# A change to a kernel

A Trainium2 kernel in Tile for eight cores. Each change is traced through the code before it is run; then its result is given, and at the end why.

## The inputs

From the reference program:

~~~python
D_MODEL = 2048
BATCH = 1
SEQ = 256
DEPTH = 2
GRID_W = 64
CTX_LEN = 256
N_MIXERS = 2
EPS = 1e-6
RWKV_HEAD = 64
RWKV_HEADS = D_MODEL // RWKV_HEAD
RWKV_LORA = max(32, int(round(1.8 * D_MODEL ** 0.5 / 32)) * 32)
RWKV_GN_EPS = 64e-5
N_SHIFT_TARGETS = 6
RET_HEADS = 8
RET_QK_HEAD = D_MODEL // RET_HEADS
RET_V_DIM = 2 * D_MODEL
RET_V_HEAD = RET_V_DIM // RET_HEADS
RET_IN_DIM = 2 * D_MODEL + 2 * RET_V_DIM
RET_CHUNK = 64
ROPE_BASE = 10000.0
N_RWKV_LAYERS = (DEPTH + N_MIXERS - 1) // N_MIXERS
N_RET_LAYERS = DEPTH // N_MIXERS
kernel_name = "hybrid_rwkv7_retention_dit_trunk"
F32 = jnp.float32
_first_inputs = setup_float32
~~~

The reference program's inputs, by name, type and shape, before any split over the cores:

~~~text
x: bfloat16 [1, 256, 2048]
c: bfloat16 [1, 2048]
ctx: bfloat16 [1, 256, 2048]
c_ctx: bfloat16 [2048]
ada_w: bfloat16 [2, 2048, 6144]
ada_b: bfloat16 [2, 6144]
norm_g: bfloat16 [2, 2048]
rk_mix: bfloat16 [1, 6, 2048]
rk_w_in: bfloat16 [1, 4, 2048, 2048]
rk_w0: bfloat16 [1, 2, 2048]
rk_w1: bfloat16 [1, 2, 2048, 96]
rk_w2: bfloat16 [1, 2, 96, 2048]
rk_a0: bfloat16 [1, 2, 2048]
rk_a1: bfloat16 [1, 2, 2048, 96]
rk_a2: bfloat16 [1, 2, 96, 2048]
rk_k_k: bfloat16 [1, 2048]
rk_k_a: bfloat16 [1, 2048]
rk_r_k: bfloat16 [1, 32, 64]
rk_ln_g: bfloat16 [1, 2048]
rk_ln_b: bfloat16 [1, 2048]
rk_w_out: bfloat16 [1, 2048, 2048]
rt_w_in: bfloat16 [1, 2048, 12288]
rt_decay_logit: bfloat16 [1, 2, 8]
rt_gn_g: bfloat16 [1, 4096]
rt_w_out: bfloat16 [1, 4096, 2048]
final_g: bfloat16 [2048]
~~~

## The kernel

This version passes the check below. Parts that the changes do not touch are left out, as marked.

~~~python
import contextlib
import math
import numpy as np
from concourse import mybir
import concourse.bass as bass
BF = mybir.dt.bfloat16
F16 = mybir.dt.float16
F32 = mybir.dt.float32
AF = mybir.ActivationFunctionType
OP = mybir.AluOpType
AX = mybir.AxisListType
P = 128
C8 = ("core_a", "core_b", "hbm")
GRP = [list(range(8))]
def input_shard_spec():
    return {
        "rk_w_in": (None, None, None, C8),
        "rk_w0": (None, None, C8),
        "rk_w2": (None, None, None, C8),
        "rk_a0": (None, None, C8),
        "rk_a2": (None, None, None, C8),
        "rk_k_k": (None, C8),
# ... lines 23 to 34 left out
    same = (s // 64) == (t // 64)
# ... lines 36 to 59 left out
def kernel(tc, ins, outs):
    nc = tc.nc
    V, S, PL, T = nc.vector, nc.scalar, nc.gpsimd, nc.tensor
    out = outs[0]
    early, late = _consts()
    CW = early.shape[1]
# ... lines 66 to 68 left out
    flip = [0]
    def evac(o, i):
        flip[0] ^= 1
        if flip[0]:
            V.tensor_copy(o, i)
        else:
            S.copy(o, i)
    def bcl(ap, n):
        return ap.unsqueeze(len(ap.shape)).to_broadcast(list(ap.shape) + [n])
    sb = tc.alloc_tile_pool(name="sb", bufs=1)
    pp = tc.alloc_tile_pool(name="pp", bufs=1, space=bass.MemoryType.PSUM)
    dp = sb
    def psA():
        return pp.tile([P, 512], F32, tag="pa", bufs=3, name="psa")
    def psB():
        return pp.tile([P, 512], F32, tag="pb", bufs=5, name="psb")
    def psBh(dt):
        return pp.tile([P, 1024], dt, tag="pb", bufs=5, name="psbh")
    def psX():
        return psB()
    def w4(shape, dt=BF):
        return sb.tile(shape, dt, tag="w4", bufs=8, name="w4")
    def q4(shape, dt):
        return sb.tile(shape, dt, tag="q4", bufs=6, name="q4")
    clk = [0.0]
    def mm_(out_, **k):
        clk[0] += 0.016 + 0.47e-3 * math.prod(out_.shape[1:])
        return tc.keep_in_program_order(T.matmul(out_, **k))
    def tp_(out_, *a):
        clk[0] += 0.016 + 0.47e-3 * math.prod(out_.shape[1:])
        return tc.keep_in_program_order(T.transpose(out_, *a))
    flags, held = {}, {}
    CAP = {"pre": 1, "st2": 1, "T": 2}
    def setf(f, lat=0.0):
        flags[f] = clk[0] + lat
    def unlock(l):
        held[l] -= 1
    def run(*gens):
        live = [[g_, 0.0, None] for g_ in gens]
        while live:
            pick, best = None, None
            for st in live:
                c_ = st[2]
                if c_ is None:
                    t_ = st[1]
                elif c_[0] == "w":
                    if c_[1] not in flags:
                        continue
                    t_ = max(st[1], flags[c_[1]])
                else:
                    if held.get(c_[1], 0) >= CAP[c_[1]]:
                        continue
                    t_ = st[1]
                if t_ <= clk[0]:
                    pick = st
                    break
                if best is None or t_ < best[0]:
                    best = (t_, st)
            if pick is None:
                assert best is not None, "streams are stuck"
                clk[0], pick = best
            if pick[2] is not None and pick[2][0] == "l":
                held[pick[2][1]] = held.get(pick[2][1], 0) + 1
            pick[2] = None
            r_ = next(pick[0], "end")
            if r_ == "end":
                live = [st for st in live if st is not pick]
            elif isinstance(r_, tuple):
                pick[2] = r_
            else:
                pick[1] = clk[0] + (r_ or 0.0)
    def ac_(*a, **k):
        return tc.keep_in_program_order(S.activation(*a, **k))
    def pl_tt(*a, **k):
        return tc.keep_in_program_order(PL.tensor_tensor(*a, **k))
    def pl_ts(*a, **k):
        return tc.keep_in_program_order(PL.tensor_scalar(*a, **k))
    idb = sb.tile([P, P], BF, name="idb")
    PL.memset(idb[:], 1.0)
    PL.affine_select(out=idb[:], in_=idb[:], pattern=[[1, P]], compare_op=OP.is_equal, fill=0.0, base=0, channel_multiplier=-1)
    idh = sb.tile([P, P], F16, name="idh")
    V.tensor_copy(idh[:], idb[:])
    ones = sb.tile([P, P], BF, name="ones")
    PL.memset(ones[:], 1.0)
    xt = []
    def load_x(i):
        t = w4([P, 2048])
        src = ins["ctx"][0] if i < 2 else ins["x"][0]
        nc.sync.dma_start(out=t[:], in_=src[(i % 2) * P : (i % 2 + 1) * P, :])
        xt.append(t)
    rowsA = sb.tile([P, P], BF, tag="rowsA", bufs=1, name="rowsA")
    rowsB = sb.tile([P, P], BF, name="rowsB")
# ... lines 161 to 166 left out
    lgr = sb.tile([P, 2], BF, name="lgr")
# ... lines 168 to 176 left out
    def load_ada(l, th):
        ws = []
        for h in range(2):
            w = w4([P, 8, 256])
            nc.sync.dma_start(
                out=w[:], in_=ins["ada_w"][l].rearrange("(k p) n -> p k n", p=P)[:, 8 * h : 8 * h + 8, bass.ds(pid * 256 + th * 2048, 256)]
            )
            ws.append(w)
        return ws
# ... lines 186 to 190 left out
    cst = sb.tile([P, CW], F16, name="cst")
    o = [0]
    def take(n):
        a = cst[:, o[0] : o[0] + n]
        o[0] += n
        return a
    LE, LT, GT, GE = take(P), take(P), take(P), take(P)
    CIND = take(2)
    MASKF, MASKR = take(P), take(P)
    LVL = [take(64) for _ in range(6)]
    I64 = take(64)
    CNT = take(6)
    eps = {}
    for v_ in (1e-6, 64e-5, 0.0):
        t_ = sb.tile([P, 1], F32, name=f"eps{len(eps)}")
        PL.memset(t_[:], v_)
        eps[v_] = t_
    def prsqrt(o_, t, mul, add):
        n_ = t.shape[0]
        S.activation(o_, t, AF.Sqrt, scale=mul, bias=eps[add][0:n_])
        V.reciprocal(o_, o_)
    lx = sb.tile([P, 2], F32, name="lx")
    lgs = sb.tile([P, 2], F32, name="lgs")
    lneg = sb.tile([P, 2], F32, name="lneg")
    l256 = sb.tile([P, 2], F32, name="l256")
    ldum = sb.tile([P, 1], F32, name="ldum")
# ... lines 217 to 223 left out
    colA = sb.tile([P, P], F32, name="colA")
    colB = sb.tile([P, P], F32, name="colB")
    def mkcol(rows, col):
        ps = psBh(BF)
        tp_(ps[:, 0:P], rows[:], idb[:])
        V.tensor_copy(col[:], ps[:, 0:P])
    mkcol(rowsA, colA)
    lora = sb.tile([97, 4, 2, 256], F16, tag="lora", bufs=1, name="lora")
    PL.memset(lora[96:97], 1.0)
    silc = sb.tile([P, 16, 2], F16, name="silc")
# ... lines 234 to 238 left out
    adao = sb.tile([P, 12, 2], F32, name="adao")
    ada0 = sb.tile([P, 8, 4, 2], F32, name="ada0")
    ada1 = sb.tile([P, 8, 8, 2], F32, name="ada1")
    def ada_mm(keys):
        for l, th in keys:
            w = adaw[l, th]
            ps = psB()
            for t2 in range(2):
                for kt in range(16):
                    mm_(ps[:, t2 * 2 : t2 * 2 + 2], lhsT=w[kt // 8][:, kt % 8, t2 * P : (t2 + 1) * P], rhs=silc[:, kt, :], start=(kt == 0), stop=(kt == 15))
            i0 = (l * 3 + th) * 2
            V.tensor_tensor(
                adao[:, i0 : i0 + 2, :], ps[:, 0:4].rearrange("p (t v) -> p t v", v=2), bcl(colB[:, 64 + i0 // 2 : 71 + i0 // 2 : 6], 2), op=OP.add
            )
    stack0 = contextlib.ExitStack()
    cc0 = stack0.enter_context(tc.collective(replica_groups=GRP, shared_outs=[ada0[:], lora[0:96], ada1[:]], sems=3))
    hT = sb.tile([P, 16, 512], F16, tag="hT", bufs=1, name="hT")
    ssq = sb.tile([P, 4], F32, name="ssq")
    dgs = sb.tile([P, 4, P], F16, tag="be", bufs=2, name="dgs")
    ssq2 = sb.tile([P, 4, 2], F32, name="ssq2")
    def xstat(n):
        jk = q4([P, 2048], F16)
        ac_(jk[:, 0:1024], xt[n][:, 0:1024], AF.Square, accum_out=ssq2[:, n, 0:1])
        jj = V.scalar_tensor_tensor(jk[:, 1024:2048], xt[n][:, 1024:2048], 1.0, xt[n][:, 1024:2048], op0=OP.mult, op1=OP.mult, accum_out=ssq2[:, n, 1:2])
        tc.keep_in_program_order(jj)
        V.tensor_tensor(ssq[:, n : n + 1], ssq2[:, n, 0:1], ssq2[:, n, 1:2], op=OP.add)
    def mk_gs(nm, g_col, shift, scale):
        G = sb.tile([P, 16, 2], F32, name="Gm" + nm)
        Sh = sb.tile([P, 16, 2], F32, name="Sh" + nm)
        pin = tc.keep_in_program_order if nm == "0" else (lambda i_: i_)
        pin(V.tensor_scalar(G[:].rearrange("p (r t) v -> p r t v", t=2), scale, 1.0, None, op0=OP.add))
        pin(V.tensor_tensor(G[:], G[:], bcl(g_col, 2), op=OP.mult))
        pin(V.tensor_copy(Sh[:].rearrange("p (r t) v -> p r t v", t=2), shift))
        return G, Sh
    def xdiag(n):
        ac_(ssq[:, n : n + 1], ssq[:, n : n + 1], AF.Sqrt, scale=1.0 / 2048, bias=eps[1e-6][:])
        V.reciprocal(ssq[:, n : n + 1], ssq[:, n : n + 1])
        V.tensor_scalar(dgs[:, n, :], idh[:], ssq[:, n : n + 1], None, op0=OP.mult)
    def xtrans(g, k2):
        ps = psB()
        for i in range(2):
            kt = k2 * 2 + i
            for n in range(2):
                mm_(ps[:, (i * 2 + n) * P : (i * 2 + n + 1) * P], lhsT=xt[g * 2 + n][:, kt * P : (kt + 1) * P], rhs=dgs[:, g * 2 + n, :], start=True, stop=True)
        evac(hT[:, 2 * k2 : 2 * k2 + 2, g * 256 : (g + 1) * 256], ps[:].rearrange("p (k t) -> p k t", k=2))
    def bcast0(sem, o_, i_, rep_):
        inc = cc0.remote_dma_broadcast_einops(o_, i_, remote_sem=cc0.sems[sem], repeat=rep_)
        return inc
    xstat(0)
# ... lines 288 to 299 left out
    def load_win(j, ws=None):
        win[j] = []
        for h in range(2):
            w = ws[h] if ws else w4([P, 8, 256])
            nc.sync.dma_start(out=w[:], in_=ins["rk_w_in"][0, j].rearrange("(k p) n -> p k n", p=P)[:, 8 * h : 8 * h + 8, :])
            win[j].append(w)
# ... lines 306 to 315 left out
    lt0 = sb.tile([P, 512], F16, name="lt0")
    nc.sync.dma_start(out=lt0[:], in_=cdram2[:, 0:512])
    bc = sb.tile([P, 5, 256], BF, name="bc")
    w2t = sb.tile([97, 4, 256], BF, tag="w2t", bufs=1, name="w2t")
    for i, (nm, bn_) in enumerate((("rk_w2", "rk_w0"), ("rk_a2", "rk_a0"))):
        nc.sync.dma_start(out=w2t[0:96, i * 2 : i * 2 + 2, :], in_=ins[nm][0].rearrange("d r n -> r d n"))
        nc.sync.dma_start(out=w2t[96:97, i * 2 : i * 2 + 2, :], in_=ins[bn_][0:1])
    for i, nm in enumerate(("rk_k_k", "rk_k_a", "rk_r_k", "rk_ln_g", "rk_ln_b")):
        src = ins[nm][:, :] if nm != "rk_r_k" else ins[nm].rearrange("o h n -> o (h n)")
        nc.sync.dma_start(out=bc[:, i, :], in_=src.to_broadcast([P, 256]))
# ... lines 326 to 331 left out
    for kt in range(16):
# ... lines 333 to 339 left out
    for k2 in range(8):
        ps = psB()
        for i in range(2):
            kt = k2 * 2 + i
# ... lines 344 to 354 left out
    dxT = sb.tile([P, 16, 512], F16, tag="dxT", bufs=1, name="dxT")
    SUB = OP.subtract
    def neg(k0, k1, sl):
        V.tensor_scalar(dxT[:, k0:k1, sl], hT[:, k0:k1, sl], -1.0, None, op0=OP.mult)
    def diff(k0, k1, dst0, src0, ln):
        e = pl_tt if dst0 < 256 and k0 in (4, 8) else V.tensor_tensor
        e(dxT[:, k0:k1, dst0 : dst0 + ln], hT[:, k0:k1, src0 : src0 + ln], hT[:, k0:k1, dst0 : dst0 + ln], op=SUB)
# ... lines 362 to 377 left out
    def mixcol(j, kt):
        return colA[:, 32 + j * 16 + kt : 33 + j * 16 + kt]
    def project(j, done, pool=(0, 1, 2, 3)):
        def mix(b4):
            t = q4([P, 4, 512], F16)
            for i in range(4):
                kt = b4 * 4 + i
                if i == 0 or (i == 3 and (b4 % 2 or b4 not in pool)):
                    V.tensor_scalar(t[:, i, :], dxT[:, kt, :], mixcol(j, kt), None, op0=OP.mult)
                elif i == 1 or b4 not in pool:
                    S.activation(t[:, i, :], dxT[:, kt, :], AF.Copy, scale=mixcol(j, kt))
                else:
                    pl_ts(t[:, i, :], dxT[:, kt, :], mixcol(j, kt), 0.0, op0=OP.mult, op1=OP.add)
            V.tensor_tensor(t[:], t[:], hT[:, b4 * 4 : b4 * 4 + 4, :], op=OP.add)
            return t
        nxt = mix(0)
        yield
        pa = [psA(), psA()]
        for b4 in range(4):
            xm, nxt = nxt, (mix(b4 + 1) if b4 < 3 else None)
            for i in range(4):
                kt = b4 * 4 + i
                for n in range(4):
                    mm_(pa[n // 2][:, (n % 2) * 256 : (n % 2) * 256 + 256], lhsT=xm[:, i, n * P : (n + 1) * P], rhs=win[j][kt // 8][:, kt % 8, :], start=(kt == 0 and n % 2 == 0), stop=(kt == 15 and n % 2 == 1))
                if kt == 15:
                    done(pa)
                yield
    def tok(dt, name, extra=(), **kw):
        return sb.tile([P, 4, *extra, 256], dt, name=name, **kw)
# ... lines 407 to 409 left out
    nrm = sb.tile([P, 16], F32, name="nrm")
    def done_k(pk):
        kkf = tok(F32, "kkf", tag="g4", bufs=2)
        sqs = sb.tile([P, 1024], F32, tag="g4", bufs=2, name="sqs")
# ... lines 414 to 422 left out
        for h in range(2):
            S.copy(k_t[:, 2 * h : 2 * h + 2, :], pk[h][:].rearrange("p (n c) -> p n c", n=2))
        V.reciprocal(nrm[:], nrm[:])
        V.tensor_tensor(kk[:].rearrange("p n (h c) -> p (n h) c", c=64), kkf[:].rearrange("p n (h c) -> p (n h) c", c=64), bcl(nrm[:], 64), op=OP.mult)
        V.tensor_scalar(nkk[:], kk[:], -0.5, None, op0=OP.mult)
    r_t = tok(F16, "r_t", tag="r_t", bufs=1)
    def done_r(pr):
        for h in range(2):
            evac(r_t[:, 2 * h : 2 * h + 2, :], pr[h][:].rearrange("p (n c) -> p n c", n=2))
    v_t = None
    def done_v(pv_):
        for h in range(2):
            vh = v_t[:, 2 * h : 2 * h + 2, :].rearrange("p n c -> p (n c)")
            S.copy(vh, pv_[h][:])
            vm = sb.tile([P, 8], F32, tag="bsum", bufs=2, name="vm")
            V.reduce_sum(vm[:], pv_[h][:].rearrange("p (g c) -> p g c", c=64), axis=AX.X)
            V.scalar_tensor_tensor(
                vc[:, 2 * h : 2 * h + 2, :].rearrange("p n (g c) -> p (n g) c", c=64), bcl(vm[:], 64), -1.0 / 64, pv_[h][:].rearrange("p (g c) -> p g c", c=64), op0=OP.mult, op1=OP.add
            )
    kds = tok(F16, "kds", tag="kds", bufs=1)
    def done_g(pg):
        for h in range(2):
            th = sb.tile([P, 512], F32, tag="ee", bufs=3, name="th")
            S.activation(th[:], pg[h][:], AF.Tanh, scale=0.5)
            V.scalar_tensor_tensor(lg_s[:, 2 * h : 2 * h + 2, :].rearrange("p n c -> p (n c)"), th[:], 1.0, pg[h][:], op0=OP.add, op1=OP.mult)
    def bonus(h):
        ns = slice(2 * h, 2 * h + 2)
        rr = ad_s[:, ns, :]
        pl_tt(rr, kds[:, ns, :], r_t[:, ns, :], op=OP.mult)
        pl_tt(rr, rr, bc[:, 2:3, :].to_broadcast([P, 2, 256]), op=OP.mult)
        bsum = sb.tile([P, 8], F32, tag="bsum", bufs=2, name="bsum")
        V.reduce_sum(bsum[:], rr.rearrange("p n (h c) -> p (n h) c", c=64), axis=AX.X)
        yield 4.0
        pl_tt(rr.rearrange("p n (h c) -> p (n h) c", c=64), v_t[:, ns, :].rearrange("p n (h c) -> p (n h) c", c=64), bcl(bsum[:], 64), op=OP.mult)
        pl_tt(rr, rr, bc[:, 4:5, :].to_broadcast([P, 2, 256]), op=OP.add)
    def gated(h):
        ns = slice(2 * h, 2 * h + 2)
        V.tensor_tensor(ad_s[:, ns, :], ad_s[:, ns, :], lg_s[:, ns, :], op=OP.mult)
        pl_tt(lg_s[:, ns, :], lg_s[:, ns, :], bc[:, 3:4, :].to_broadcast([P, 2, 256]), op=OP.mult)
    gk, gr = project(1, done_k, (3,)), project(0, done_r, ())
    next(gk)
    hm = sb.tile([P, 16, 2, 32], F16, tag="GM0", bufs=1, name="hm")
    dm = sb.tile([P, 16, 2, 32], F16, tag="GM1", bufs=1, name="dm")
    xls = []
    for g in range(2):
        S.copy(hm[:, :, g, :], hT[:, :, bass.ds(pid * 32 + g * 256, 32)])
        S.copy(dm[:, :, g, :], dxT[:, :, bass.ds(pid * 32 + g * 256, 32)])
    lo = sb.tile([96, 4, 64], F16, name="lo")
    psl = psB()
    for i in range(2):
        xl = sb.tile([P, 16, 64], F16, tag=f"GM{2 + i}", bufs=1, name="xl")
# ... lines 474 to 476 left out
    for _ in range(10):
# ... lines 478 to 497 left out
    for _ in gk:
# ... lines 499 to 501 left out
    hka = sb.tile([P, 256], F16, name="hka")
    omka = sb.tile([P, 256], F16, name="omka")
# ... lines 504 to 506 left out
    hc64 = sb.tile([P, 1], F32, name="hc64")
    PL.memset(hc64[:], -64.0 * hc)
    cbias = sb.tile([P, 2, 6], F32, name="cbias")
# ... lines 510 to 513 left out
    WC = sb.tile([P, 4, 4, 2], F32, name="WC")
    tA = [sb.tile([P, 4, 2, P], BF, name=f"tA{n}") for n in range(4)]
    GM = [sb.tile([P, 8, 2, P], BF, name=f"GM{n}") for n in range(4)]
    I64b = sb.tile([P, 64], BF, name="I64b")
    tc.keep_in_program_order(V.tensor_copy(I64b[:], I64))
    I8 = I64.unsqueeze(1).to_broadcast([P, 8, 64])
    NT = [GM[n][:, :, 0, 0:64] for n in range(4)]
    MK = [GM[n][:, :, 1, 0:64] for n in range(4)]
    RB = [GM[n][:, :, 0, 64:128] for n in range(4)]
    RK = [GM[n][:, :, 1, 64:128] for n in range(4)]
    TR, Xs = NT, MK
    ALS = {}
    def b2(ap):
        return ap.unsqueeze(1).to_broadcast([P, 2, 256])
    PRE = {}
    def pre(n):
        lsl = (n // 2, slice((n % 2) * P, (n % 2) * P + P))
        pw, pa_ = psB(), psB()
        for d in range(2):
            mm_(pw[:, d * 256 : d * 256 + 256], lhsT=lora[:, d, lsl[0], lsl[1]], rhs=w2t[:, d, :], start=True, stop=True)
        tw = sb.tile([P, 2, 256], F16, tag="tw", bufs=2, name="tw")
# ... lines 535 to 537 left out
        ta = sb.tile([P, 2, 256], F16, tag="a_", bufs=3, name="ta")
        S.activation(ta[:].rearrange("p d c -> p (d c)"), pa_[:], AF.Tanh, scale=0.5)
        yield 1.3
        bn = sb.tile([P, 2, 256], F16, tag="a_", bufs=3, name="bn")
        V.scalar_tensor_tensor(bn[:], ta[:], 1.0, b2(nkk[:, n, :]), op0=OP.add, op1=OP.mult)
        kd = sb.tile([P, 2, 256], F16, tag="a_", bufs=3, name="kd")
# ... lines 544 to 547 left out
        pss = []
        for i, (mf, mr) in enumerate(((LE, GE), (LT, GT), (GT, LT))):
            ps = psB()
            mm_(ps[:, 0:256], lhsT=mf, rhs=tw[:, 0, :], start=True, stop=True)
            mm_(ps[:, 256:512], lhsT=mr, rhs=tw[:, 1, :], start=True, stop=True)
            pss.append(ps)
        psw = psB()
        for d in range(2):
            for ct in range(2):
# ... lines 557 to 559 left out
        def ex(i, sg_, tg="eb", bufs=4):
            e = sb.tile([P, 2, 256], BF, tag=tg, bufs=bufs, name=tg)
            for d in range(2):
                S.activation(e[:, d, :], pss[i][:, d * 256 : d * 256 + 256], AF.Exp, scale=sg_ * hc, bias=cbias[:, (0 if sg_ > 0 else 1), 2 * i + d : 2 * i + d + 1])
            return e
        def tmp(nm):
            return sb.tile([P, 2, 256], BF, tag=nm, bufs=4 if nm == "al" else 2, name=nm)
        al, be, ka = tmp("al"), tmp("be"), tmp("ka")
# ... lines 568 to 579 left out
    def st2(n):
        epl, be, ka, tmp = PRE[n]
# ... lines 582 to 584 left out
        tB = sb.tile([P, 4, 2, P], BF, tag="tB", bufs=1, name="tB")
        for dst, pair in ((tB, (be, ka)), (tA[n], (al, ro))):
            ps = psBh(BF)
            for dc in range(4):
                for k3 in range(2):
                    tp_(ps[:, (dc * 2 + k3) * P : (dc * 2 + k3 + 1) * P], pair[k3][:, dc // 2, (dc % 2) * P : (dc % 2 + 1) * P], idb[:])
            S.copy(dst[:].rearrange("p a b t -> p (a b t)"), ps[:])
            yield 0.5
        for d in range(2):
# ... lines 594 to 597 left out
                    for hh in range(2):
                        for q in range(2):
                            mm_(
                                ps2[hh][q * 64 : q * 64 + 64, (ct * 2 + bk) * P : (ct * 2 + bk + 1) * P],
                                lhsT=tB[hh * 64 : hh * 64 + 64, d * 2 + ct, bk, q * 64 : q * 64 + 64],
                                rhs=tA[n][hh * 64 : hh * 64 + 64, d * 2 + ct, :, q * 64 : q * 64 + 64],
                                start=True,
                                stop=True,
                            )
            for hh in range(2):
                u0 = (d * 2 + hh) * 2
                V.tensor_tensor(
                    GM[n][:, u0 : u0 + 2].rearrange("p c b t -> p (c b) t"), ps2[hh][:, 0:512].rearrange("p (x t) -> p x t", t=P), mask, op=OP.mult
                )
            yield 0.2
    def umm(ps, lhs, rhs):
        for u in range(8):
            for q in range(2):
                qs = slice(q * 64, q * 64 + 64)
                mm_(ps[qs, u * 64 : u * 64 + 64], lhsT=lhs(u, qs), rhs=rhs(u, qs), start=True, stop=True)
    ORD = (0, 1, 3, 2)
    Tm, Tt = {}, {}
    def nlv(n, i, on_v=False):
        t = sb.tile([P, 8, 64], BF, tag="nl", bufs=4, name="nl")
        (V.tensor_tensor if on_v else pl_tt)(t[:], NT[n], LVL[i].unsqueeze(1).to_broadcast([P, 8, 64]), op=OP.mult)
        return t
    def newT(nm):
        return sb.tile([P, 8, 64], BF, tag=nm, bufs=3, name=nm)
    def v8(ps):
        return ps[:, 0:512].rearrange("p (u t) -> p u t", u=8)
    def tlev_a(n, i, nl):
        ps = psX()
        umm(ps, lambda u, qs: nl[qs, u, :], lambda u, qs: Tm[n][qs, u, :])
        Y = sb.tile([P, 8, 64], BF, tag="Y", bufs=4, name="Y")
        V.tensor_tensor(Y[:], v8(ps), I8, op=OP.add)
        return Y
    def tlev_b(n, i, Y):
        p2 = psX()
        umm(p2, lambda u, qs: Y[qs, u, :], lambda u, qs: Tt[n][qs, u, :])
        if i == 5:
            evac(TR[n], v8(p2))
            return
        p1 = psX()
        umm(p1, lambda u, qs: Tt[n][qs, u, :], lambda u, qs: Y[qs, u, :])
        a, b = newT("Tm"), newT("Tt")
        S.copy(b[:], v8(p2))
        S.copy(a[:], v8(p1))
        Tm[n], Tt[n] = a, b
    def csl(hh, ct):
        return slice(ct * P + hh * 64, ct * P + hh * 64 + 64)
    UQ = [(d, hh, ct, q) for d in range(2) for ct in range(2) for hh in range(2) for q in range(2)]
    def uix(d, hh, ct):
        return (d * 2 + hh) * 2 + ct
    def mm_hk(lhs, rhs):
        ps = [psB(), psB()]
        for d, hh, ct, q in UQ:
            qs = slice(q * 64, q * 64 + 64)
            po = ps[q][hh * 64 : hh * 64 + 64, (d * 2 + ct) * 64 : (d * 2 + ct) * 64 + 64]
            pairs = list(zip(lhs(d, hh, ct, qs), rhs(d, hh, ct, qs)))
            for i_, (l_, r_) in enumerate(pairs):
                mm_(po, lhsT=l_, rhs=r_, start=(i_ == 0), stop=(i_ == len(pairs) - 1))
        return [p_[:, 0:256].rearrange("p (a t) -> p a t", a=4) for p_ in ps]
    Ahs, DWs = {}, {}
    def st_ah(n):
        ps = psX()
        for d, hh, ct, q in UQ:
            qs = slice(q * 64, q * 64 + 64)
            u = uix(d, hh, ct)
            mm_(ps[qs, u * 64 : u * 64 + 64], lhsT=TR[n][qs, u, :], rhs=ALS[n][qs, d, csl(hh, ct)], start=True, stop=True)
        Ahs[n] = sb.tile([P, 8, 64], BF, tag="Y", bufs=4, name="Ah")
        evac(Ahs[n][:], v8(ps))
        DWs[n] = sb.tile([P, 4, 2, 64], F16, tag="nl", bufs=4, name="DW")
        V.tensor_tensor(DWs[n][:], I64.unsqueeze(1).unsqueeze(1).to_broadcast([P, 4, 2, 64]), bcl(WC[:, :, n, :], 64), op=OP.mult)
    def st_p(n):
        pm = mm_hk(lambda d, hh, ct, qs: (Ahs[n][qs, uix(d, hh, ct), :],), lambda d, hh, ct, qs: (bep[qs, n, d, csl(hh, ct)],))
        for q in range(2):
            V.tensor_tensor(PT[n][:, :, q, :], pm[q], DWs[n][:, :, q, :], op=OP.add)
    def st_r(n):
        pr = mm_hk(lambda d, hh, ct, qs: (Ahs[n][qs, uix(d, hh, ct), :],), lambda d, hh, ct, qs: (RB[n][qs, uix(d, hh, ct), :],))
        for q in range(2):
            rt = tA[n][:, :, 1, q * 64 : q * 64 + 64]
            V.tensor_tensor(rt, pr[q], rt, op=OP.add)
    v_t = tok(F16, "v_t", tag="v_t", bufs=1)
    vc = tok(F16, "vc")
    lg_s, ad_s = q4([P, 4, 256], F32), q4([P, 4, 256], F32)
    xoTs = []
    def ada_gen():
        for l, th in ((0, 2), (1, 0), (1, 1), (1, 2)):
            w = adaw[l, th]
            ps = psA()
            for t2 in range(2):
                for kt in range(16):
                    mm_(
                        ps[:, t2 * 2 : t2 * 2 + 2], lhsT=w[kt // 8][:, kt % 8, t2 * P : (t2 + 1) * P], rhs=silc[:, kt, :], start=(kt == 0), stop=(kt == 15)
                    )
                    if kt % 8 == 7:
                        yield
            i0 = (l * 3 + th) * 2
            V.tensor_tensor(
                adao[:, i0 : i0 + 2, :], ps[:, 0:4].rearrange("p (t v) -> p t v", v=2), bcl(colB[:, 64 + i0 // 2 : 71 + i0 // 2 : 6], 2), op=OP.add
            )
        ps = pp.tile([P, 1024], BF, tag="pa", bufs=3, name="psxo")
        for kt in range(16):
            tp_(ps[:, kt * 64 : kt * 64 + 64], xo[:, kt * P : (kt + 1) * P], idb[0:64, 0:64])
        xoTs.append(sb.tile([P, 16, 64], BF, name="xoT"))
        S.copy(xoTs[0][:].rearrange("p k t -> p (k t)"), ps[:])
        yield
    gv, gg = project(2, done_v), project(3, done_g)
    gate0 = sb.tile([P, 16, 2], F32, name="gate0")
    gate1 = sb.tile([P, 16, 2], F32, name="gate1")
    gsv = []
    def ada_bcast(inc):
        cc0.wait_inc(cc0.sems[2], inc, acquire=[ada1[:]])
        stack0.close()
        V.tensor_copy(gate0[:].rearrange("p (r t) v -> p r t v", t=2), ada1[:, :, 0:2, :])
        V.tensor_copy(gate1[:].rearrange("p (r t) v -> p r t v", t=2), ada1[:, :, 6:8, :])
        gsv[:] = mk_gs("1", colB[:, 16:32], ada1[:, :, 2:4, :], ada1[:, :, 4:6, :])
    def vsl(qs, n, hh, ct):
        return vc[qs, n, ct * P + hh * 64 : ct * P + hh * 64 + 64]
    TX = TR
    def st_x(n):
        ps = psX()
        umm(ps, lambda u, qs: MK[n][qs, u, :], lambda u, qs: vsl(qs, n, (u // 2) % 2, u % 2))
        evac(Xs[n], v8(ps))
    def st_tx(n):
        ps = psX()
        umm(ps, lambda u, qs: TR[n][qs, u, :], lambda u, qs: Xs[n][qs, u, :])
        evac(TX[n], v8(ps))
    def st_g(n):
        pg_ = mm_hk(
            lambda d, hh, ct, qs: (kap[qs, n, d, csl(hh, ct)], bep[qs, n, d, csl(hh, ct)]),
            lambda d, hh, ct, qs: (vsl(qs, n, hh, ct), TX[n][qs, uix(d, hh, ct), :]),
        )
        for q in range(2):
            evac(Gs[n][:, :, q, :], pg_[q])
    def tgen(n):
        nl = nlv(n, 0, n > 1)
        yield 0.8
        Tm[n], Tt[n] = newT("Tm"), newT("Tt")
        ps = psX()
        umm(ps, lambda u, qs: nl[qs, u, :], lambda u, qs: I64b[qs, :])
        V.tensor_tensor(Tm[n][:], v8(ps), I8, op=OP.add)
        V.tensor_tensor(Tt[n][:], nl[:], I8, op=OP.add)
        nl = nlv(n, 1, n > 1)
        yield 1.1
        for i in range(1, 6):
            Y = tlev_a(n, i, nl)
            yield 1.1
            tlev_b(n, i, Y)
            if i < 5:
                nl = nlv(n, i + 1, n > 1)
            yield 1.3
    PT = [sb.tile([P, 4, 2, 64], F16, name=f"PT{n}") for n in range(4)]
    Gs = {}
    def post(pair):
        if pair[0] == 0:
            g01 = q4([P, 2, 4, 2, 64], F32)
            Gs[0], Gs[1] = g01[:, 0], g01[:, 1]
        else:
            for n, t in ((2, "tB"), (3, "w2t")):
                Gs[n] = sb.tile([P, 4, 2, 64], F32, tag=t, bufs=1, name="gs")[:]
        for n in pair:
            st_ah(n)
            yield 0
            st_x(n)
            yield 0
        for n in pair:
            st_tx(n)
            yield 0.2
        setf(f"tx{pair[0]}", 0.5)
        for n in pair:
            st_p(n)
            yield 0.2
        for n in pair:
            st_g(n)
            yield 0.4
        yield 0.4
    Sst = [{}, {}]
    def scan(s0, s1):
        for s in range(s0, s1):
            for d in range(2):
                c = s if d == 0 else (3 - s if s < 4 else 11 - s)
                n, q = c // 2, c % 2
                Sn = sb.tile([P, 2, 64], BF, name=f"S{d}_{s + 1}")
                G_ = Gs[n][:, d * 2 : d * 2 + 2, q, :]
                if s == 0:
                    V.tensor_copy(Sn[:], G_)
                else:
                    ps = psB()
                    for ct in range(2):
                        for hh in range(2):
                            hs = slice(hh * 64, hh * 64 + 64)
                            mm_(ps[hs, ct * 64 : ct * 64 + 64], lhsT=PT[n][hs, d * 2 + ct, q, :], rhs=Sst[d][s][hs, ct, :], start=True, stop=True)
                    V.tensor_tensor(Sn[:], ps[:, 0:128].rearrange("p (a t) -> p a t", a=2), G_, op=OP.add)
                Sst[d][s + 1] = Sn
            yield 0.8
    po1 = [None, None]
    def st_o1(n):
        h = n // 2
        if po1[h] is None:
            po1[h] = psA()
        for ct in range(2):
            for hh in range(2):
                for q in range(2):
                    qs = slice(q * 64, q * 64 + 64)
                    c0 = (n % 2) * 256 + (ct * 2 + hh) * 64
                    po = po1[h][qs, c0 : c0 + 64]
                    for d in range(2):
                        mm_(po, lhsT=RK[n][qs, uix(d, hh, ct), :], rhs=vsl(qs, n, hh, ct), start=(d == 0), stop=False)
                        mm_(po, lhsT=RB[n][qs, uix(d, hh, ct), :], rhs=TX[n][qs, uix(d, hh, ct), :], start=False, stop=(d == 1))
    def side(pair):
        yield ("w", f"tx{pair[0]}")
        if pair[0]:
            yield ("w", "g")
        for n in pair:
            st_r(n)
            yield 0.1
        for n in pair:
            st_o1(n)
            yield 0.1
        setf(f"side{pair[0]}", 1.0)
    yT = sb.tile([P, 2, 512], BF, tag="yT", bufs=1, name="yT")
    hv = [{}, {}]
    def o_pso(h):
        pso = hv[h]["pso"] = [psB(), psB()]
        for n2 in range(2):
            n = 2 * h + n2
            for q in range(2):
                c = n * 2 + q
                qs = slice(q * 64, q * 64 + 64)
                for ct in range(2):
                    for hh in range(2):
                        hs = slice(hh * 64, hh * 64 + 64)
                        seq = [(d, s) for d, s in ((0, c), (1, 3 - c if c < 4 else 11 - c)) if s > 0]
                        for i, (d, s) in enumerate(seq):
                            mm_(
                                pso[hh][qs, (n2 * 2 + ct) * 64 : (n2 * 2 + ct) * 64 + 64],
# ... lines 835 to 839 left out
    def o_a(h):
        oc = hv[h]["oc"] = sb.tile([P, 4, 2, 64], F32, tag="ee", bufs=3, name="oc")
        for hh in range(2):
            S.copy(oc[:, :, hh, :], hv[h]["pso"][hh][:, 0:256].rearrange("p (c t) -> p c t", t=64))
        hv[h]["o4"] = oc[:].rearrange("p c h t -> p (c h) t")
        hv[h]["of"] = oc[:].rearrange("p c h t -> p (c h t)")
        V.tensor_tensor(hv[h]["of"], hv[h]["of"], po1[h][:], op=OP.add)
    def o_c(h):
        sq = hv[h]["sq"] = sb.tile([P, 8, 64], F32, tag="r_t", bufs=1, name="osq")
        S.activation(sq[:], hv[h]["o4"], AF.Square)
    def o_d(h):
        va = hv[h]["va"] = sb.tile([P, 8], F32, tag="va", bufs=2, name="va")
        V.reduce_sum(va[:], hv[h]["sq"][:], axis=AX.X)
        S.activation(va[:], va[:], AF.Sqrt, scale=1.0 / 64, bias=eps[64e-5][:])
    def o_d2(h):
        lg = lg_s[:, 2 * h : 2 * h + 2, :].rearrange("p n c -> p (n c)")
        V.tensor_tensor(hv[h]["of"], hv[h]["of"], lg, op=OP.mult)
    def o_e(h):
        va = hv[h]["va"]
        V.reciprocal(va[:], va[:])
        V.tensor_tensor(hv[h]["o4"], hv[h]["o4"], bcl(va[:], 64), op=OP.mult)
    def o_f(h):
        yb = sb.tile([P, 512], BF, tag="eb", bufs=4, name="yb")
        V.tensor_tensor(yb[:], hv[h]["of"], ad_s[:, 2 * h : 2 * h + 2, :].rearrange("p n c -> p (n c)"), op=OP.add)
        ps = psBh(BF)
        for ct in range(2):
            for n2 in range(2):
                tp_(ps[:, (ct * 2 + n2) * P : (ct * 2 + n2 + 1) * P], yb[:, n2 * 256 + ct * P : n2 * 256 + (ct + 1) * P], idb[:])
        S.copy(yT[:, :, h * 256 : (h + 1) * 256], ps[:, 0:512].rearrange("p (c t) -> p c t", c=2))
    def outs(h):
        o_pso(h)
        ac_(ldum[:], eps[1e-6][:], AF.Sqrt)
        o_a(h)
        o_c(h)
        o_d2(h)
        o_d(h)
        o_e(h)
        yield 5.5
        o_f(h)
        yield 0.9
    rw = ins["rt_w_in"][0].rearrange("(k p) n -> p k n", p=P)
    def load_qk(lst, base):
        for h in range(2):
            w = w4([P, 8, 256])
            nc.sync.dma_start(out=w[:], in_=rw[:, 8 * h : 8 * h + 8, bass.ds(pid * 256 + base, 256)])
            lst.append(w)
    def load_vg(eng, lst, base):
        for h in range(4):
            w = w4([P, 4, 512])
            eng.dma_start(out=w[:], in_=rw[:, 4 * h : 4 * h + 4, bass.ds(pid * 512 + base, 512)])
            lst.append(w)
    def front(n, prev):
        yield ("l", "pre")
        if prev is not None:
            yield ("w", f"st2{prev}")
        for l_ in pre(n):
            yield l_
        unlock("pre")
        setf(f"pre{n}", 2.0)
        yield ("w", "r")
        yield ("w", f"pre{n}")
        yield ("l", "st2")
        for l_ in st2(n):
            yield l_
        unlock("st2")
        setf(f"st2{n}")
        yield 0.9
        yield ("l", "T")
        for l_ in tgen(n):
            yield l_
        unlock("T")
        setf(f"T{n}")
    def s_r():
        for _ in gr:
            yield 0
        setf("r", 0.8)
    def s_v():
        yield ("w", "r")
        for _ in gv:
            yield 0.3
        setf("v", 0.8)
    def s_ada():
        yield ("w", "v")
        yield ("w", "g")
        for _ in ada_gen():
            yield 0
        inc = bcast0(2, ada1[:].rearrange("p r a v -> p r (a v)"), adao[:, 4:12, :].rearrange("p a v -> p (a v)"), "R p f -> S p R f")
        setf("ada")
        yield 5.0
        ada_bcast(inc)
        setf("ada1")
    def s_g():
        yield ("w", "v")
        for _ in gg:
            yield 0.5
        setf("g", 3.0)
    def s_bon(h):
        yield ("w", "v")
        yield ("w", f"pre{2 * h}")
        yield ("w", f"pre{2 * h + 1}")
        for l_ in bonus(h):
            yield l_
        yield ("w", "g")
        gated(h)
        setf(f"bon{h}", 1.0)
    dmk = sb.tile([P, 4, 256], F16, name="dmk")
    wo, wq, wk, wv, wg, wro = [], [], [], [], [], []
    def s_dmk():
        yield ("w", "T0")
        DIFF = lt0[:]
        l16 = sb.tile([P, 1], F32, name="l16")
        PL.memset(l16[:], -math.log(16.0))
        tc.keep_in_program_order(V.tensor_scalar(l256[:], l256[:], -math.log(16.0), None, op0=OP.add))
        d2 = sb.tile([P, 512], F32, tag="ee", bufs=3, name="d2")
        d3 = sb.tile([P, 512], F32, tag="ee", bufs=3, name="d3")
        ac_(d2[:], DIFF, AF.Exp, scale=lgs[:, 0:1], bias=l256[:, 0:1])
        ac_(d3[:], DIFF, AF.Exp, scale=lneg[:, 1:2], bias=l256[:, 1:2])
        dmc = dmk[:, 0:2, :].rearrange("p a b -> p (a b)")
        dml = dmk[:, 2:4, :].rearrange("p a b -> p (a b)")
        V.tensor_tensor(dmc, d2[:], d3[:], op=OP.add)
        tc.keep_in_program_order(V.tensor_scalar(d2[:], DIFF, 0.0, lgs[:, 0:1], op0=OP.max, op1=OP.mult))
        tc.keep_in_program_order(V.tensor_scalar(d3[:], DIFF, 0.0, lneg[:, 1:2], op0=OP.min, op1=OP.mult))
        V.tensor_tensor(d2[:], d2[:], d3[:], op=OP.add)
        ac_(dml, d2[:], AF.Exp, bias=l16[:])
    def s_loads():
        yield ("w", "v")
        yield ("w", "ada")
        for ct in range(2):
            w = w4([P, 2048])
            nc.sync.dma_start(out=w[:], in_=ins["rk_w_out"][0].rearrange("(c p) n -> p c n", p=P)[:, ct, :])
            wo.append(w)
        load_qk(wk, 2048)
        load_vg(nc.sync, wv, 4096)
        load_qk(wq, 0)
        setf("loads", 3.0)
    rs1 = sb.tile([P, 2, 32], F32, tag="rowsA", bufs=1, name="rs1")
    def evac_g(o_, i_, sc):
        flip[0] ^= 1
        if flip[0]:
            V.tensor_scalar(o_, i_, sc, None, op0=OP.mult)
        else:
            S.activation(o_, i_, AF.Copy, scale=sc)
    def wout(cc, g):
        for dt in range(16):
            if dt % 2 == 0:
                pa = psA()
            for ct in range(2):
                mm_(
                    pa[:, (dt % 2) * 256 : (dt % 2) * 256 + 256], lhsT=wo[ct][:, dt * P : (dt + 1) * P], rhs=yT[:, ct, g * 256 : (g + 1) * 256], start=(ct == 0), stop=(ct == 1)
                )
            if dt % 2:
                for i in range(2):
                    evac_g(EX['ys'][:, dt - 1 + i, g * 256 : (g + 1) * 256], pa[:, i * 256 : i * 256 + 256], gate0[:, dt - 1 + i, g : g + 1])
                yield
            if dt % 8 == 7:
                c = dt // 8
                cc.remote_dma_broadcast_einops(
                    EX['rec'][:, g, c], EX['ys'][:, 8 * c : 8 * c + 8, g * 256 : (g + 1) * 256], remote_sem=cc.sems[g * 2 + c], rearrange="R p x (S t) -> S p R x t"
                )
    def xnext(cc, g):
        pst = psB()
        sq1 = sb.tile([P, 16, 32], BF, tag="tw", bufs=2, name="sq1")
        h1 = sb.tile([P, 16, 32], F16, tag="a_", bufs=3, name="h1")
        x1g = sb.tile([P, 16, 32], F32, tag="ee", bufs=3, name="x1g")
        pss = []
        for c in range(2):
            ks = slice(8 * c, 8 * c + 8)
            ps = psB()
            pss.append(ps)
            mm_(ps[:, 0:256], lhsT=idb[:], rhs=xoTs[0][:, ks, g * 32 : g * 32 + 32], start=True, stop=False)
            cc.wait_inc(cc.sems[g * 2 + c], 16, acquire=[EX['rec'][:, g, c]])
# ... lines 1011 to 1025 left out
        if g == 1:
            EX["x1h"] = x1h = sb.tile([P, 2, 16, 32], BF, tag="v_t", bufs=1, name="x1h")
            for c in range(2):
                ks = slice(8 * c, 8 * c + 8)
                pv = pss[c][:, 0:256].rearrange("p (x t) -> p x t", t=32)
                S.copy(x1h[:, 0, ks, :], pv)
                V.tensor_tensor(x1h[:, 1, ks, :], pv, x1h[:, 0, ks, :], op=OP.subtract)
    def hsl(kt, g, a, b):
        return EX['h1T'][g][kt // 8][:, kt % 8, a:b]
    psk, psv = [None, None], [None] * 4
    def ret(g):
        psk[g] = psA()
        psv[2 * g], psv[2 * g + 1] = psB(), psB()
        if g:
            psk.append(psA())
        for kt in range(16):
            st, sp = kt == 0, kt == 15
# ... lines 1043 to 1051 left out
                        psk[2][:, ct * 256 : ct * 256 + 256], lhsT=wq[kt // 8][:, kt % 8, ct * P : (ct + 1) * P], rhs=hsl(kt, g, 0, 256), start=(st and ct == 0), stop=(sp and ct == 1)
                    )
            yield
    cch = {}
    EX = {}
    KV = {}
    def alloc_exchange():
        EX['rec'] = sb.tile([P, 2, 2, 8, 8, 32], BF, tag="hT", bufs=1, name="rec")
        EX['ys'] = sb.tile([P, 16, 512], BF, tag="dxT", bufs=1, name="ys")
        EX['h1T'] = [[sb.tile([P, 8, 256], F16, tag=f"GM{i}", bufs=1, name="h1T") for i in range(2)], [q4([P, 8, 256], F16) for i in range(2)]]
        return EX['rec'], EX['h1T']
    class Late:
        def __getattr__(self, k_):
            return getattr(cch["cc"], k_)
    cc = Late()
    stack = contextlib.ExitStack()
    def open_exchange():
        rec_, h1T_ = alloc_exchange()
        cch["cc"] = stack.enter_context(tc.collective(replica_groups=GRP, shared_outs=[rec_[:]] + [t[:] for hg in h1T_ for t in hg], sems=8))
    def s_a():
        yield ("w", "T0")
        yield ("w", "T1")
        yield ("w", "v")
        for l_ in post((0, 1)):
            yield l_
        for l_ in scan(0, 4):
            yield l_
        setf("scanA")
        yield ("w", "side0")
        yield ("w", "bon0")
        for l_ in outs(0):
            yield l_
        yield ("w", "loads")
        yield ("w", "ada1")
        open_exchange()
        for _ in wout(cc, 0):
            yield 0
        yield 3.5
        for l_ in xnext(cc, 0):
            yield l_
        setf("h1c", 4.0)
    def s_b():
        yield ("w", "T3")
        yield ("w", "T2")
        for l_ in post((3, 2)):
            yield l_
        yield ("w", "scanA")
        for l_ in scan(4, 7):
            yield l_
        yield ("w", "side3")
        yield ("w", "bon1")
        for l_ in outs(1):
            yield l_
        for _ in wout(cc, 1):
            yield 0
        yield 3.5
        for l_ in xnext(cc, 1):
            yield l_
    def s_ret():
        yield ("w", "h1c")
        for c in range(2):
            cc.wait_inc(cc.sems[4 + c], 16, acquire=[EX['h1T'][0][c][:]])
        for _ in ret(0):
            yield 0
        KV["k"] = sb.tile([P, 2, 2, 256], F16, tag="kds", bufs=1, name="kT")
        KV["v"] = q4([P, 4, 512], F16)
        S.copy(KV["k"][:, :, 0, :], psk[0][:].rearrange("p (c t) -> p c t", c=2))
        for n in range(2):
            evac(KV["v"][:, n, :], psv[n][:])
    with stack:
        run(front(0, None), s_r(), front(1, None), s_a(), side((0, 1)), s_v(), s_bon(0), s_dmk(), front(3, 0), s_bon(1), s_g(), front(2, 1), s_b(), side((3, 2)), s_ada(), s_loads(), s_ret())
        for ct in range(2):
            V.tensor_copy(ldum[:], wo[ct][:, 0:1])
        for c in range(2):
            cc.wait_inc(cc.sems[6 + c], 16, acquire=[EX['h1T'][1][c][:]])
    kT, vv = KV["k"], KV["v"]
    load_vg(nc.sync, wg, 8192)
    for h in range(4):
        w = w4([P, 2048])
        nc.sync.dma_start(out=w[:], in_=ins["rt_w_out"][0].rearrange("(c p) n -> p c n", p=P)[:, h, :])
        wro.append(w)
    lt = q4([P, 512], F16)
    nc.sync.dma_start(out=lt[:], in_=cdram2[:, 512:1024])
    COS, SIN = lt[:, 0:256], lt[:, 256:512]
    gnb = sb.tile([P, 512], BF, tag="be", bufs=2, name="gnb")
    nc.sync.dma_start(out=gnb[:], in_=ins["rt_gn_g"][:, :].to_broadcast([P, 512]))
    qT = sb.tile([P, 2, 256], F16, tag="Tm", bufs=3, name="qT")
    for _ in ret(1):
        pass
    psq = psk[2]
    def rope(dst, a, b):
        ts = [sb.tile([P, 256], F32, tag="nl", bufs=4, name="rp") for _ in range(4)]
        V.tensor_tensor(ts[0][:], a, COS, op=OP.mult)
        V.tensor_tensor(ts[1][:], b, SIN, op=OP.mult)
        V.tensor_tensor(ts[2][:], a, SIN, op=OP.mult)
        V.tensor_tensor(ts[3][:], b, COS, op=OP.mult)
        V.tensor_tensor(dst(0), ts[0][:], ts[1][:], op=OP.subtract)
        V.tensor_tensor(dst(1), ts[2][:], ts[3][:], op=OP.add)
    rope(lambda i: kT[:, i, 1, :], psk[1][:, 0:256], psk[1][:, 256:512])
    rope(lambda i: qT[:, i, :], psq[:, 0:256], psq[:, 256:512])
    for n in range(2, 4):
        S.copy(vv[:, n, :], psv[n][:])
    psg = [psB(), psB()]
    sgs = []
    for n in range(2):
        for kt in range(16):
            mm_(psg[n][:], lhsT=hsl(kt, 1, n * P, (n + 1) * P), rhs=wg[kt // 4][:, kt % 4, :], start=(kt == 0), stop=(kt == 15))
        sg = sb.tile([P, 512], F32, tag="ee", bufs=3, name="sg2")
        S.activation(sg[:], psg[n][:], AF.Silu)
        V.tensor_tensor(sg[:], sg[:], gnb[:], op=OP.mult)
        sgs.append(sg)
    S.activation(ldum[:], eps[1e-6][:], AF.Sqrt)
    sm = sb.tile([P, 4, 256], BF, tag="yT", bufs=1, name="sm")
    for m2 in range(2):
        ps = psB()
        for i in range(2):
            for kt in range(2):
                mm_(ps[:, i * 256 : i * 256 + 256], lhsT=kT[:, kt, m2, i * P : (i + 1) * P], rhs=qT[:, kt, :], start=(kt == 0), stop=(kt == 1))
        V.tensor_tensor(sm[:, m2 * 2 : m2 * 2 + 2, :], ps[:].rearrange("p (i t) -> p i t", i=2), dmk[:, m2 * 2 : m2 * 2 + 2, :], op=OP.mult)
    y2T = sb.tile([P, 4, 256], BF, tag="kds", bufs=1, name="y2T")
    psos = [psA(), psA()]
    for n in range(2):
        for m in range(4):
            mm_(psos[n][:], lhsT=sm[:, m, n * P : (n + 1) * P], rhs=vv[:, m, :], start=(m == 0), stop=(m == 3))
    for n in range(2):
        os_ = sb.tile([P, 1], F32, tag="os_", bufs=2, name="os_")
        jk = sb.tile([P, 512], BF, tag="eb", bufs=4, name="jk2")
        S.activation(jk[:], psos[n][:], AF.Square, accum_out=os_[:])
        prsqrt(os_[:], os_[:], 1.0 / 512, 1e-6)
        y2 = sb.tile([P, 512], BF, tag="tw", bufs=2, name="y2")
        V.scalar_tensor_tensor(y2[:], psos[n][:], os_[:], sgs[n][:], op0=OP.mult, op1=OP.mult)
        ps = psBh(BF)
        for c in range(4):
            tp_(ps[:, c * P : (c + 1) * P], y2[:, c * P : (c + 1) * P], idb[:])
        evac(y2T[:, :, n * P : (n + 1) * P], ps[:, 0 : 4 * P].rearrange("p (c t) -> p c t", c=4))
    zr = sb.tile([P, 2, 4096], BF, tag="dxT", bufs=1, name="zr")
    zs = zr[:, 0].rearrange("p (k t) -> p k t", t=256)
    rec2 = zr[:, 1].rearrange("p (c r k t) -> p c r k t", c=2, r=8, k=8)
    fin = sb.tile([P, 8, 512], BF, tag="hT", bufs=1, name="fin")
    zf = sb.tile([P, 16, 32], BF, tag="a_", bufs=3, name="zf")
    sq2 = sb.tile([P, 16, 32], BF, tag="tw", bufs=2, name="sq2")
    zt = sb.tile([P, 512], BF, tag="eb", bufs=4, name="zt")
    with tc.collective(replica_groups=GRP, shared_outs=[rec2, fin[:]], sems=3) as cc:
        for c in range(2):
            for d2_ in range(4):
                pa = psA()
                for i in range(2):
                    dt = c * 8 + d2_ * 2 + i
                    for ct in range(4):
                        mm_(pa[:, i * 256 : i * 256 + 256], lhsT=wro[ct][:, dt * P : (dt + 1) * P], rhs=y2T[:, ct, :], start=(ct == 0), stop=(ct == 3))
                for i in range(2):
                    dt = c * 8 + d2_ * 2 + i
                    evac_g(zs[:, dt, :], pa[:, i * 256 : i * 256 + 256], gate1[:, dt, 1:2])
            cc.remote_dma_broadcast_einops(rec2[:, c], zs[:, 8 * c : 8 * c + 8, :], remote_sem=cc.sems[c], rearrange="R p x (S t) -> S p R x t")
        pst2 = psB()
        pzt = psBh(BF)
        for c in range(2):
            ks = slice(8 * c, 8 * c + 8)
            ps = psB()
            for i in range(2):
                mm_(ps[:, 0:256], lhsT=idb[:], rhs=EX["x1h"][:, i, ks, :], start=(i == 0), stop=False)
# ... lines 1213 to 1224 left out
        rs2 = sb.tile([P, 1], F32, name="rs2")
# ... lines 1226 to 1231 left out
    for qd in range(4):
        (nc.sync, nc.scalar)[qd % 2].dma_start(out=ov[qd], in_=fin[32 * qd : 32 * qd + 32])
    pp.release()
    sb.release()
~~~

## The check

Each version is built for the chip and then run in the instruction-level simulator with its race detector on. The run must end, and the outputs must be finite and agree with the reference within bounds. A version can fail by a data race, a semaphore race, a deadlock, NaN or inf, wrong values, a read of memory that it has not written, or a refusal by the build. The simulator fills memory that was never written with NaN and refuses most reads of bytes that still belong to an earlier tile. Tile gives a tile its slot at its first write; tiles of one tag take their slots in the order in which the code first writes them, while other ready work may be reordered; a deadlock over slots is found when the kernel is built.

## Change 1, to the kernel above

~~~diff
--- before.py
+++ after.py
@@ -665,7 +665,7 @@
             u = uix(d, hh, ct)
             mm_(ps[qs, u * 64 : u * 64 + 64], lhsT=TR[n][qs, u, :], rhs=ALS[n][qs, d, csl(hh, ct)], start=True, stop=True)
         Ahs[n] = sb.tile([P, 8, 64], BF, tag="Y", bufs=4, name="Ah")
-        evac(Ahs[n][:], v8(ps))
+        S.copy(Ahs[n][:], v8(ps))
         DWs[n] = sb.tile([P, 4, 2, 64], F16, tag="nl", bufs=4, name="DW")
         V.tensor_tensor(DWs[n][:], I64.unsqueeze(1).unsqueeze(1).to_broadcast([P, 4, 2, 64]), bcl(WC[:, :, n, :], 64), op=OP.mult)
     def st_p(n):
@@ -718,18 +718,18 @@
     def st_x(n):
         ps = psX()
         umm(ps, lambda u, qs: MK[n][qs, u, :], lambda u, qs: vsl(qs, n, (u // 2) % 2, u % 2))
-        evac(Xs[n], v8(ps))
+        S.copy(Xs[n], v8(ps))
     def st_tx(n):
         ps = psX()
         umm(ps, lambda u, qs: TR[n][qs, u, :], lambda u, qs: Xs[n][qs, u, :])
-        evac(TX[n], v8(ps))
+        S.copy(TX[n], v8(ps))
     def st_g(n):
         pg_ = mm_hk(
             lambda d, hh, ct, qs: (kap[qs, n, d, csl(hh, ct)], bep[qs, n, d, csl(hh, ct)]),
             lambda d, hh, ct, qs: (vsl(qs, n, hh, ct), TX[n][qs, uix(d, hh, ct), :]),
         )
         for q in range(2):
-            evac(Gs[n][:, :, q, :], pg_[q])
+            S.copy(Gs[n][:, :, q, :], pg_[q])
     def tgen(n):
         nl = nlv(n, 0, n > 1)
         yield 0.8
@@ -920,9 +920,10 @@
         setf("v", 0.8)
     def s_ada():
         yield ("w", "v")
-        yield ("w", "g")
-        for _ in ada_gen():
-            yield 0
+        for i_, _ in enumerate(ada_gen()):
+            yield 0.2
+            if i_ == 7:
+                yield ("w", "g8")
         inc = bcast0(2, ada1[:].rearrange("p r a v -> p r (a v)"), adao[:, 4:12, :].rearrange("p a v -> p (a v)"), "R p f -> S p R f")
         setf("ada")
         yield 5.0
@@ -930,13 +931,17 @@
         setf("ada1")
     def s_g():
         yield ("w", "v")
-        for _ in gg:
-            yield 0.5
+        for i_, _ in enumerate(gg):
+            if i_ == 9:
+                setf("g8")
+            yield 0.25
         setf("g", 3.0)
     def s_bon(h):
         yield ("w", "v")
         yield ("w", f"pre{2 * h}")
         yield ("w", f"pre{2 * h + 1}")
+        yield ("w", "T0")
+        yield ("w", "T1")
         for l_ in bonus(h):
             yield l_
         yield ("w", "g")
@@ -1119,7 +1124,7 @@
         for n in range(2):
             evac(KV["v"][:, n, :], psv[n][:])
     with stack:
-        run(front(0, None), s_r(), front(1, None), s_a(), side((0, 1)), s_v(), s_bon(0), s_dmk(), front(3, 0), s_bon(1), s_g(), front(2, 1), s_b(), side((3, 2)), s_ada(), s_loads(), s_ret())
+        run(front(0, None), s_r(), front(1, None), s_a(), side((0, 1)), s_v(), s_ada(), s_bon(0), s_dmk(), front(3, 0), s_bon(1), s_g(), front(2, 1), s_b(), side((3, 2)), s_loads(), s_ret())
         for ct in range(2):
             V.tensor_copy(ldum[:], wo[ct][:, 0:1])
         for c in range(2):
~~~

### Trace

1. Hunks in order.
 - `st_ah`, `st_x`, `st_tx`, `st_g`: `evac` becomes `S.copy` into `Ah` (tag Y), `Xs`, `TX`, `Gs`. The `flip` parity of later `evac` calls shifts.
 - `s_ada`: its `("w", "g")` at the start goes. It yields 0.2 per step and waits on a new flag `g8` after item 7. It uses PSUM tag `pa` (3 slots).
 - `s_g`: sets `g8` at item 9, and its yield goes from 0.5 to 0.25. It uses two `pa` tiles.
 - `s_bon`: two added waits, T0 and T1. It touches `ad_s` and tag bsum.
 - `run(...)`: `s_ada()` moves from near the end to just after `s_v()`.

2. The copies. `S.copy(Ahs[n][:], v8(ps))` reads fp32 PSUM and writes bf16 SBUF, and `Gs` is fp32 SBUF. The Trainium skill's PSUM page gives ScalarE reads of PSUM at any dtype, and the outputs are in SBUF, so the narrow-write rule for PSUM does not apply. `TX = TR`: the copy overwrites what the matmuls of the same `umm` read, but it also reads their `ps`, so it depends on all of them. The values are unchanged. The parity shift only swaps VectorE and ScalarE for plain copies and for `evac_g`, whose two arms compute the same product. Closed.

3. `s_bon`. Could the added waits form a cycle in `run`? T0 and T1 are set by `front(0, None)` and `front(1, None)`, which wait on r, pre0, pre1 and the locks, never on bon. `s_a` waits on T0 and T1 itself before it waits on `bon0`. No cycle among flags.

4. Is `g8` always set? `project` yields once after `mix(0)` (item 0), then once per kt (items 1 to 16). Item 9 follows kt = 8, and `setf("g8")` runs there. `s_g` waits only on v. In `s_ada` the generator yields 4 times per `(l, th)` (t2 0 and 1, kt 7 and 15), so item 7 is the end of the second group's matmuls, before that group's `V.tensor_tensor`. Flags alone give no "streams are stuck".

5. Slots of `pa`, bufs=3. `gg` opens `pa = [psA(), psA()]` and holds both until `done(pa)` at kt = 15. Each `ada_gen` group opens one. `st_o1` opens `po1[h] = psA()`, whose last reader is `V.tensor_tensor(hv[h]["of"], hv[h]["of"], po1[h][:], op=OP.add)` in `o_a`.
 Before the change `s_ada` waited for g, so the sets were {gg, gg, po1[0]} and then {po1[0], po1[1], ada}: three each. `side((3, 2))` still waits for g, so `po1[1]` stays out. `side((0, 1))` waits only for tx0.
 After the change groups 3 and 4 run from `g8`, while `gg` still has kt 9 to 15 to issue. The set there is {gg, gg, ada}. Is `po1[0]` open as well? Then four are wanted of three.

6. What would four mean? All matmuls go through `mm_`, which keeps TensorE in program order. Say `po1[0]` is open and group 3's first matmul is written between gg's kt 8 and kt 15. It needs a slot.
 - The two gg tiles are released only after matmuls that stand later in the same order.
 - `po1[0]` is released by `o_a(0)`, in `outs(0)`, after `yield ("w", "bon0")`. `s_bon(0)` waits for g before `gated(0)`. In the data also, `o_a` reads `pso`, whose matmuls `o_pso(0)` issues later on TensorE.
 All three releases stand behind the blocked matmul. The reverse order, `po1[0]` opened while an ada tile and the two gg tiles are unfinished, is blocked in the same way when the ada tile still has matmuls to come. Where only the ada tile's unpinned VectorE add is missing, as at item 7, that add can be scheduled ahead and free the slot.
 The question is therefore whether gg finishes before `st_o1(0)` in the order that `run` produces.

7. Costs by `clk`. A 64-column matmul costs 0.016 + 0.030 = 0.046, so one `umm` of 16 costs 0.74. A 256-column one costs 0.136, so one `project` step of 4 costs 0.545, and 16 steps cost 8.7. An ada step of 8 two-column matmuls costs 0.135.
 `tgen` has one first `umm`, then 5 levels: `tlev_a` 0.74, gap 1.1, `tlev_b` 1.5 (0.74 at level 5), gap 1.3. With T0 and T1 both live, the list serves them first. They take about 4.4 of each cycle of 4.6 to 5, leaving room for about one 0.545 step.

8. Where does v end? `run` picks the first ready stream. `s_r` yields 0 and stands ahead of `front(1, None)`, so `pre(1)` starts only after r. Take r as time 0. Until about 14, the st2 of n = 0 and 1 (each about 1.2 of transposes plus 32 matmuls of 0.076), `pre(1)` and the start of T0 take most of the clock; `s_v` gets some 5 of its 16 steps. T0 then runs to about 34 and T1 to about 38, and `s_v` gains roughly one step a cycle, a few more once T0 ends. So v ends near the end of T1, perhaps after it. The left-out parts of `pre` and `st2` blur this by a few units.

9. After v. `s_g` waits for v with its latency of 0.8, then needs 8.7 of TensorE time. `s_a` waits on T0, T1 and v, and stands ahead of `s_ada`, `front(3, 0)` and `s_g`. `post((0, 1))` issues st_ah, st_x, st_ah, st_x with `yield 0`, so it is always ready and nothing lower runs in about 3 units. Two st_tx follow with 0.2 gaps, and tx0 is set with 0.5 latency. `side` then issues two st_r (0.74 each) and opens `po1[0]` in `st_o1(0)`: about 6 to 8 after post began. In that time st_p, st_g, ada steps and front 3 all come ahead of gg.
 For gg to end first, v would have to end well over a dozen units before T1, since only about one step fits per cycle while both T streams live. Step 8 gives nothing like that. gg is then unfinished, often only a few steps in, when `po1[0]` is first written.

10. Follow it. `po1[0]` is open. gg proceeds to item 9 and sets `g8`; `s_ada` stands ahead of `s_g`, so group 3's `psA()` and its first `mm_` come before gg's kt 9 to 15. Holders: `po1[0]` and two gg tiles. The wait never ends, and the build finds it as a cycle over slots.
 Could `po1[0]` fall between `g8` and gg's end instead? Groups 3 and 4 are then in flight with gg, and a fourth tile is still wanted, which mostly blocks too.

11. Remaining places. Tag q4 (6): two mix tiles, `lg_s`, `ad_s` and `g01` make five. Tag w4 (8): where `load_ada` is called for the later groups is left out, so nothing is concluded. bsum and r_t readers keep their order relative to `outs`. The broadcast of `adao` still follows `ada_gen`, and `wait_inc` with its acquire is unchanged.

12. Weighing. The arithmetic and new engine choices are sound. The dropped wait on g was what kept `pa` within three tiles: gg's pair plus `po1[0]` leaves no slot for an ada group. Priority in `run` puts `po1[0]` before gg's end. The forecast is a deadlock over the `pa` slots, found at build; the only way out is gg finishing unexpectedly early.

Verdict before the run: it deadlocks (chance of passing: 17 in 100).

### Result

The version deadlocked.

~~~text
concourse.bass_interp.DeadlockException: Deadlock detected!
Tile psa_2406 (needed by I-2407, InstMatmult from kernel.py::96) is waiting for a slot of tag 'pa' of pool 'pp' (bufs=3); all of that tag's slots are held by psa_2228, psa_2393, psa_2394.
Tile w4_644 (needed by I-645, InstDMACopy from kernel.py::496) is waiting for a slot of tag 'w4' (without tag= or offset=, a tile's tag is its name) of pool 'sb' (bufs=8); all of that tag's slots are held by w4_624, w4_626, w4_632, w4_634, w4_636, w4_638, w4_640, w4_642.
If the tiles on a line above must be live at the same time, raise bufs= for their tag or give some of them another tag.
Core 0, ins I-646, InstDMACopy from kernel.py::497 deadlocked waiting for instruction I-645, InstDMACopy from kernel.py::496 to start in instruction I-646
Core 0, ins I-2408, InstMatmult from kernel.py::96 deadlocked waiting for instruction I-2407, InstMatmult from kernel.py::96 to start in instruction I-2408
Core 0, ins I-2409, InstMatmult from kernel.py::96 deadlocked waiting for instruction I-2408, InstMatmult from kernel.py::96 to start in instruction I-2409
Core 0, ins I-2418, InstMatmult from kernel.py::96 deadlocked waiting for instruction I-2417, InstMatmult from kernels/t
~~~

## Trying a fix

Steps 5, 6 and 10 found the shortage: psa_2393 and psa_2394 are gg's pair, psa_2228 is likely po1[0], and psa_2406, likely already group 2's ada tile, is the fourth. The w4 line likely follows from it. `st_o1` must wait for g; `st_r` need not.

~~~diff
--- before.py
+++ after.py
@@ -813,4 +813,5 @@
             st_r(n)
             yield 0.1
+        yield ("w", "g")
         for n in pair:
             st_o1(n)
~~~

Before g the tag pa then holds at most gg's pair and one ada tile; afterwards, while `ada_gen` still runs, at most `po1[0]`, `po1[1]` and one ada tile, three each. `outs(0)` already needed g through `bon0`, so no new flag cycle arises. `st_r` stays early and releases the `Ah` tiles of tag Y. The remaining risk is a second shortage in w4 or pb that the earlier ada work brings and the first deadlock hid; left-out lines prevent a full count, but success is likelier. Chance of passing: 77 in 100.

The patched version passed the check.

The run confirms that holding `st_o1` until g removes the deadlock with the early ada work kept, and that w4 needs no edit; it does not show which tile `psa_2228` or `psa_2406` was. The patched version was not run on a chip. The patch cures the fault. It gives up the overlap of `st_o1(0)` and `st_o1(1)` with gg; for `side((3, 2))` the added wait is already met.

## Why change 1 failed

The rule that decides the case comes from the code and the message: with TensorE order pinned by `mm_`, a matmul that waits for a slot holds back every later matmul, so no slot can come free whose release needs one of those. In the passing kernel the `yield ("w", "g")` of `s_ada` protected the `pa` tag, because no ada tile was opened while gg's pair was.

On a chip. The build stops while the instructions are being ordered, so no program exists and nothing reaches a chip.

The trace in hindsight. Step 5 decided it, with step 6 giving the pinned TensorE order.

Step 10 is false in where it puts the block: at group 3's `psA()`, after "gg proceeds to item 9 and sets `g8`". Group 3 needs `g8`, so nine gg steps, 9 × 4 = 36 matmuls. If `psa_2393` and `psa_2394` are gg's pair, only eleven numbers lie between `psa_2394` and `psa_2406`, on a counter that tiles and instructions appear to share. So the block likely came before `g8`. Steps 5 and 10 looked for the ada tile only in groups 3 and 4; groups 1 and 2 wait only for v, as gg does, so they can already overlap gg before `g8`.

The patched version keeps that overlap and delays `po1[0]` instead, which leaves three tiles at most.

Steps 8 and 9 rested on estimates through left-out `pre` and `st2` lines; the result settles only that gg was unfinished.

To carry over. When a change removes a flag wait between streams that share a PSUM tag, count the tiles open at once across all of them against `bufs`, and check whether each release stands behind the blocked matmul in the pinned TensorE order.
